# A change to a kernel

A Trainium2 kernel in raw Bass. Each change is traced through the code before it is run; then its result is given, and at the end why.

## The inputs

From the reference program:

~~~python
D_MODEL = 1024
BATCH = 1
SEQ = 2048
DEPTH = 1
DEC_BATCH = 1
DEC_SEQ = 64
PAST_LEN = 128
CHUNK = 64
ATTN_HEADS = 4
ATTN_HEAD_DIM = D_MODEL // 16
D_ATTN_QK = ATTN_HEADS * 2 * ATTN_HEAD_DIM
D_ATTN = ATTN_HEADS * 2 * ATTN_HEAD_DIM
REC_HEADS = 4
REC_KEY_DIM = D_MODEL // 8
REC_VAL_DIM = D_MODEL // 8
D_REC_K = REC_HEADS * REC_KEY_DIM
D_REC = REC_HEADS * REC_VAL_DIM
D_MIX = D_ATTN + D_REC
SPLIT_SIZES = (D_ATTN_QK, D_ATTN_QK, D_ATTN, D_ATTN, D_REC_K, D_REC_K, D_REC, D_REC)
PROJ_WIDTH = 2 * D_ATTN_QK + 2 * D_ATTN + 2 * D_REC_K + 2 * D_REC
Q_BLOCK = 128
EPS = 1e-6
ATTN_SCALE = ATTN_HEAD_DIM ** -0.5
kernel_name = 'hybrid_diffattn_hgrn2_streaming'
_drawn_inputs = setup_inputs
def setup_inputs(seed: int = 0) -> dict:
    key = jax.random.key(seed)
    ks = jax.random.split(key, 13)
    nrm = jax.random.normal
    f32 = jnp.float32
    return {
        'x_prompt': nrm(ks[0], (BATCH, SEQ, D_MODEL), f32),
        'x_sample': nrm(ks[1], (DEC_BATCH, DEC_SEQ, D_MODEL), f32),
        'cache_k': nrm(ks[2], (DEPTH, DEC_BATCH, PAST_LEN, ATTN_HEADS, 2 * ATTN_HEAD_DIM), f32),
        'cache_v': nrm(ks[3], (DEPTH, DEC_BATCH, PAST_LEN, ATTN_HEADS, 2 * ATTN_HEAD_DIM), f32),
        'state_h': 0.5 * nrm(ks[4], (DEPTH, DEC_BATCH, REC_HEADS, REC_KEY_DIM, REC_VAL_DIM), f32),
        'norm_g': 1.0 + 0.02 * nrm(ks[5], (DEPTH, D_MODEL), f32),
        'w_in': nrm(ks[6], (DEPTH, D_MODEL, PROJ_WIDTH), f32) * D_MODEL ** -0.5,
        'lambda_qk': 0.1 * nrm(ks[7], (DEPTH, 4, ATTN_HEAD_DIM), f32),
        'subln_g': 1.0 + 0.02 * nrm(ks[8], (DEPTH, 2 * ATTN_HEAD_DIM), f32),
        'rec_lb': 0.1 * nrm(ks[9], (DEPTH + 1, D_REC_K), f32),
        'rec_norm_g': 1.0 + 0.02 * nrm(ks[10], (DEPTH, REC_VAL_DIM), f32),
        'w_out': nrm(ks[11], (DEPTH, D_MIX, D_MODEL), f32) * D_MIX ** -0.5,
        'final_g': 1.0 + 0.02 * nrm(ks[12], (D_MODEL,), f32),
    }
def setup_inputs(seed=0):
    import zlib
    import numpy as np
    out = dict(_drawn_inputs(seed))
    spreads = {}
    factors = {}
    for name, (base, spread) in spreads.items():
        noise = np.random.default_rng([zlib.crc32(name.encode()), seed]).standard_normal(out[name].shape)
        drawn = base * np.exp(spread * noise) if base else spread * noise
        out[name] = jnp.asarray(drawn.astype(out[name].dtype))
    for name, factor in factors.items():
        out[name] = (out[name] * factor).astype(out[name].dtype)
    return out
~~~

## The kernel

This version passes the check below. Parts that the changes do not touch are left out, as marked.

~~~python
from contextlib import ExitStack
import numpy as np
import concourse.bass as bass
from concourse import mybir
P = 128
D_MODEL = 1024
SEQ = 2048
DEC = 64
PAST = 128
HEADS = 4
HD = 64
VD = 128
CHUNK = 64
KT = D_MODEL // P
PT = SEQ // P
NT = PT + 1
SAMPLE = NT - 1
# ... lines 18 to 29 left out
    return t if t < PT else CACHE_SLOT + 1
def keys_of(t):
    if t < PT:
        return 0, P * (t + 1)
    return CACHE_SLOT * P, PAST + DEC
def chunks_of(t):
    k0, n = keys_of(t)
    return [(k0 + c, min(512, n - c), c) for c in range(0, n, 512)]
def blocks_of(t, c):
    k0, w, _ = chunks_of(t)[c]
    return [(b, (k0 + b) // P, min(P, w - b)) for b in range(0, w, P)]
def slot3(t):
    return 2 if t == SAMPLE else t % 2
def lo_of(b, kt):
    before = 0 if b else 1
    if kt in LO_POOL:
        return "w_lo_pool", before * len(LO_POOL) + LO_POOL.index(kt) + 1
    return "w_lo_vec", before * (KT - len(LO_POOL)) + kt + 1 - sum(j < kt for j in LO_POOL)
def hi_of(b, kt):
    return (0 if b else KT) + kt + 1
NCH = sum(len(chunks_of(t)) for t in range(NT))
# ... lines 51 to 57 stand in the diff
def build(nc, x_prompt, x_sample, cache_k, cache_v, state_h, norm_g, w_in, lambda_qk, subln_g, rec_lb,
          rec_norm_g, w_out, final_g, y_prompt, y_sample, new_k_prompt, new_v_prompt, new_h_prompt,
          new_k_sample, new_v_sample, new_h_sample):
    f32, f32r, i32 = mybir.dt.float32, mybir.dt.float32r, mybir.dt.int32
    ALU, ACT, AX = mybir.AluOpType, mybir.ActivationFunctionType, mybir.AxisListType
    ctx = ExitStack()
    with ctx:
        def sb(name, shape, dt=f32):
            return ctx.enter_context(nc.sbuf_tensor(name, shape, dt))
        def ps(name):
            return ctx.enter_context(nc.psum_tensor(name, [P, 2, 512], f32))
        xs = nc.dram_tensor("xs", [NT, P, 2 * KT * P], f32).ap()
# ... lines 70 to 76 stand in the diff
        scores = sb("scores", [P, 2, SEQ])
        bias = sb("bias", [P, SEQ])
        at = sb("at", [P, 2, 512])
        qn = sb("qn", [P, 4, P])
        q2 = sb("q2", [P, 2, 2, P], f32r)
        kn = sb("kn", [P, 2, P])
        zz = sb("zz", [P, 2, P])
        ez = sb("ez", [P, 2, P])
        gate = sb("gate", [P, 3, 2, P])
        fb = sb("fb", [P, 3, P])
        rc = sb("rc", [P, 3, P])
        nb = sb("nb", [P, P])
        vr = sb("vr", [P, 3, P])
        lf = sb("lf", [P, P])
        qt = sb("qt", [P, P])
        kt_ = sb("kt_", [P, P])
        dd = sb("dd", [P, NX, P])
        xx = sb("xx", [P, NX, P])
        total = sb("total", [P, 3])
        kq = sb("kq", [P, 2, NS, P])
        kl, ql = kq[:, 0], kq[:, 1]
        masked = sb("masked", [P, NS - 1, P])
        causal = sb("causal", [P, NS - 1, P])
        st = sb("st", [P, P])
        kd = sb("kd", [P, P])
        state = sb("state", [P, P])
        state_s = sb("state_s", [P, P])
        mx = sb("mx", [P, 2, 2, P])
        junk = sb("junk", [P, 2 * P])
        junk_rows = (bias[:, D_MODEL:2 * D_MODEL],
                     dd[:, 0:8, :].rearrange("p a c -> p (a c)"))
        x_raw = (w_raw[:, 0, :], w_raw[:, 3, :])
        x_norm, x_gain = w_raw[:, 1, :], w_raw[:, 2, :]
        w_raw0 = ([scores[:, m, 1024 * a:1024 * a + 1024] for m in range(2) for a in range(2)]
                  + [vv[:, 8 * a:8 * a + 8, :].rearrange("p k c -> p (k c)") for a in range(2)]
                  + [bias[:, 1024 * a:1024 * a + 1024] for a in range(2)])
# ... lines 113 to 119 stand in the diff
        xn = vv[:, 0:2 * KT, :].rearrange("p (a k) c -> p a (k c)", a=2)
        kc = sb("kc", [P, 2, P])
        ident = sb("ident", [P, P])
        ones = sb("ones", [P, P])
        gains2 = sb("gains2", [P, 2, P])
        tables = (at[:, :, :].rearrange("p a c -> p (a c)").bitcast(i32), scores[:, 1, 1024:2048].bitcast(i32))
        lamv = masked[:, 0:2, :].rearrange("p a (b d) -> p (a b) d", b=2)
        lbr = sb("lbr", [P, 2, HEADS])
        lbw = sb("lbw", [P, 4, HEADS])
        lb = sb("lb", [P, HEADS])
        oml = sb("oml", [P, HEADS])
        lbh = sb("lbh", [P, 2])
        lam = sb("lam", [P, 6])
        half = sb("half", [P, 2])
        ssq = sb("ssq", [P, 2])
        ms = sb("ms", [P, 2])
        rs = sb("rs", [P, 2])
        tsq = sb("tsq", [P, 2])
        tms = sb("tms", [P, 2])
        trs = sb("trs", [P, 2])
        rsa = sb("rsa", [P, 1])
# ... lines 141 to 149 left out
        PER = dict(
            w_hi_ready=2 * KT, w_freed=2 * (KT - 1), proj_b=NT, proj_done=NT, a_evac=NT, b_evac=NT, qk_nat=NT, qk_hi=NT + 1,
# ... lines 152 to 166 left out
        S = {name: ctx.enter_context(nc.semaphore(name)) for name in list(PER) + [
            "x_in0", "x_in1", "gains_in", "const_in", *(f"raw_in{b}{kt}" for b in range(2) for kt in range(KT)), "xs_out0",
# ... lines 169 to 172 left out
            "apart", "f0_t", "f0_hi", "f0_lo", "fo_t", "fo_hi", "fo_lo", "fo_mm", "fo_add", "fo_sq", "fo_rs", "fo_y"]}
        def need(eng, h, name, n):
            eng.wait_ge(S[name], h * PER[name] + (PRIME.get(name, 0) + n))
        def apart(eng):
            eng.sem_inc(S["apart"], 1)
# ... lines 178 to 212 left out
        def _(sp):
            def raw_load(weights, b, kt):
                place = raw_piece(weights, b, kt)
                if weights is None:
                    sp.dma_start(place, w_out[0, kt * P:(kt + 1) * P, 512 * b:512 * b + 512]
                                 ).then_inc(S[f"raw_in{b}{kt}"], 16)
                else:
                    rows = w_in[0, kt * P:(kt + 1) * P, :].rearrange("p (g h c) -> p g h c", g=8, h=HEADS)
                    sp.dma_start(place.rearrange("p (g c) -> p g c", g=4),
                                 rows[:, 4 * b:4 * b + 4, bass.ds(weights, 1), :].rearrange("p g o c -> p g (o c)")
                                 ).then_inc(S[f"raw_in{b}{kt}"], 16)
# ... lines 224 to 241 left out
            for kt in range(2):
                raw_load(0, 1, kt)
            rows_load(1)
            for kt in range(2, KT):
                raw_load(0, 1, kt)
            for kt in range(KT):
                raw_load(0, 0, kt)
# ... lines 249 to 257 left out
            def mix_store(h, t):
                need(sp, h, "fin_done", t + 1)
                apart(sp)
                sp.dma_start(mix[t, :, :, bass.ds(h, 1), :].rearrange("p b o c -> p b (o c)"),
                             mx[:, t % 2, :, :]).then_inc(S[f"mix_out{t % 2}"], 16)
                if t == PT - 1:
                    sp.dma_start(new_h_prompt[0, 0, bass.ds(h, 1)].rearrange("o d v -> (o d) v"), state[:, :]
                                 ).then_inc(S["h_out"], 16)
            def sample_store(h):
                mix_store(h, SAMPLE)
                sp.dma_start(new_h_sample[0, 0, bass.ds(h, 1)].rearrange("o d v -> (o d) v"), state_s[:, :]
                             ).then_inc(S["hs_out"], 16)
            def load_heads(i, par):
                if not (isinstance(i, int) and i == 0):
                    sp.wait_ge(S["fo_t"], 2 * i + (par - 1))
                    apart(sp)
                sp.dma_start(heads_in[:, par, :],
                             mix[bass.ds(2 * i + par, 1)].rearrange("o p b h c -> (o p) (b h c)")
                             ).then_inc(S[f"mixin{par}"], 16)
            def head(h, last):
                def one_head(ap):
# ... lines 279 to 295 stand in the diff
                        sp.wait_ge(S[f"xs_out{t}"], 16 * XR_PER[t])
                    need(sp, h, "proj_done", done)
                    apart(sp)
                    x_load(t)
                for t in range(NT):
                    if first:
                        if t + 2 < NT:
                            rows_load(t + 2)
                        if t == 0:
                            xs_store(0)
                        if t < NT - 1:
                            xs_store(t + 1)
                    elif 1 <= t and t + 2 < NT:
                        need(sp, h, "proj_done", t)
                        apart(sp)
                        x_load(t + 2)
                    if t == 3:
                        if first:
                            need(sp, h, "proj_done", 1)
                        else:
                            need(sp, h - 1, "pv_done", NT)
                            apart(sp)
                            sp.wait_ge(S["hs_out"], 16 * h)
                            apart(sp)
                            need(sp, h - 1, "qk_t", NT + 1)
                        for d in range(2):
                            sp.dma_start(kc[:, :, HD * d:HD * d + HD],
                                         one_head(cache_k[0, 0]).rearrange("t (m e) -> t m e", m=2)
                                         ).then_inc(S["cache_in"], 16)
                        sp.dma_start(vv[:, CACHE_SLOT, :], one_head(cache_v[0, 0])).then_inc(S["cache_in"], 16)
                        sp.dma_start(state_s[:, :], state_h[0, 0, bass.ds(h, 1)].rearrange("o d v -> (o d) v")
                                     ).then_inc(S["cache_in"], 16)
                    if t == (SAMPLE - 1 if first else 2):
# ... lines 329 to 335 stand in the diff
                        need(sp, h, "proj_done", SAMPLE)
                        need(sp, h, "mix_out0", 16 * (EVEN - 1))
# ... lines 338 to 346 stand in the diff
                    r0, n = (t * P, P) if t < PT else (0, DEC)
                    sp.dma_start(one_head(ko[0, 0, r0:r0 + n]), kn[0:n, t % 2, :]).then_inc(S[f"k_out{t % 2}"], 16)
                    sp.dma_start(one_head(vo[0, 0, r0:r0 + n]), vv[0:n, slot_of(t), :]).then_inc(S["v_out"], 16)
# ... lines 350 to 357 stand in the diff
                        sample_store(h - 1)
            head(0, False)
            for h in range(1, HEADS - 1):
                head(h, False)
            head(HEADS - 1, True)
            def load_rows(i, par):
                sp.dma_start(rows_in[:, par, :], flat(x_rows[bass.ds(2 * i + par, 1)])
                             ).then_inc(S[f"rowsin{par}"], 16)
            def epi_store(i, par):
                sp.wait_ge(S["fo_y"], 2 * i + (par + 1))
                apart(sp)
                sp.dma_start(flat(y_rows[bass.ds(2 * i + par, 1)]), xn[:, par, :]).then_inc(S[f"y_out{par}"], 16)
            need(sp, HEADS - 1, "mix_out1", 16 * ODD)
            load_heads(1, 0)
            need(sp, HEADS - 1, "at_t", NCH - 1)
            for par in range(2):
                load_rows(0, par)
            need(sp, HEADS - 1, "neg_max", NT)
            sp.dma_start(gains[:, :], final_g.rearrange("(o d) -> o d", o=1).to_broadcast([P, D_MODEL])
                         ).then_inc(S["gains_in"], 16)
            load_heads(1, 1)
# ... lines 379 to 396 left out
            apart(sp)
            past(sp, "y_out1", 16 * ODD)
            apart(sp)
            need(sp, HEADS - 1, "k_out0", 16 * EVEN)
            apart(sp)
            need(sp, HEADS - 1, "k_out1", 16 * ODD)
            apart(sp)
            need(sp, HEADS - 1, "v_out", 16 * NT)
            apart(sp)
            need(sp, HEADS - 1, "h_out", 16)
            apart(sp)
            sp.wait_ge(S["hs_out"], 16 * HEADS)
            apart(sp)
        @block.tensor
        def _(pe):
# ... lines 412 to 414 left out
            def x_transposes(t):
# ... lines 416 to 420 left out
                for kt in range(KT):
# ... lines 422 to 425 left out
            def project(h, t, first):
                before = (h, t - 1) if t > 0 else None if first else (h - 1, SAMPLE)
# ... lines 428 to 430 left out
                if first:
# ... lines 432 to 435 left out
                steps = [(b, kt) for b in (1, 0) for kt in range(KT)]
                for b, kt in steps:
                    if kt == 0:
                        need(pe, h, ("a_evac", "pb_free")[b], t)
                    if b == 0 and kt == 6:
                        transpose_recurrence(h, t, first)
# ... lines 442 to 445 left out
                    if t == 0:
                        name, n = lo_of(b, kt)
                        need(pe, h, "w_hi_ready", hi_of(b, kt))
                        need(pe, h, name, n)
                    for part in range(2):
                        x = xr[:, slot, part, kt, :]
                        for w in ((w_hi, w_lo) if part == 0 else (w_hi,)):
                            last = mm(pab[:, b, :], x, w[:, kt, 512 * b:512 * b + 512],
                                      start=(kt == 0 and part == 0 and w is w_hi),
                                      stop=(kt == KT - 1 and part == 1))
                    if t == SAMPLE and kt < KT - 1:
                        last.then_inc(S["w_freed"], 1)
                    if b == 1 and kt >= 1:
                        if first and kt == (2 if t > 0 else KT - 1) and t < NT - 1:
# ... lines 460 to 462 left out
                    if b == 0 and kt == 0:
                        for c, m in units[KT - after:]:
                            qk(*before, c, m)
                    if kt == KT - 1:
                        last.then_inc(S[("proj_done", "proj_b")[b]], 1)
            def rec_scores(h, t):
# ... lines 469 to 479 left out
                apart(pe)
# ... lines 481 to 493 left out
            def attend(h, t, first, following):
# ... lines 495 to 500 left out
                if first and t + 2 < NT:
                    pe.wait_ge(S["x_lo"], t + 3)
                def transposes(c):
                    u = at_use(h, t, c)
                    need(pe, h, "t_evac", u - 1)
                    apart(pe)
                    need(pe, h, "combined", at_index[t, c] + 1)
                    apart(pe)
# ... lines 509 to 521 left out
                for c in range(len(chunks)):
# ... lines 523 to 526 left out
                    if c == len(chunks) - 1 and following:
                        transpose_qk(*following)
# ... lines 529 to 532 left out
            def transpose_recurrence(h, t, first):
                if first and t + 1 < NT:
# ... lines 535 to 567 left out
            def head(h, first):
                for t in range(NT):
                    project(h, t, first)
                    before = (h, t - 1) if t > 0 else None if first else (h - 1, SAMPLE)
                    if before:
                        attend(*before, first, (h, t))
# ... lines 574 to 585 left out
            def first_project():
                pe.wait_ge(S["fo_lo"], 1)
                need(pe, HEADS - 1, "a_evac", NT)
                for b, kt in [(b, kt) for b in (1, 0) for kt in range(KT)]:
# ... lines 590 to 593 left out
                    name, n = lo_of(b, kt)
                    need(pe, HEADS, "w_hi_ready", hi_of(b, kt))
                    need(pe, HEADS, name, n)
                    for part in range(2):
                        for w in ((w_hi, w_lo) if part == 0 else (w_hi,)):
                            last = mm(pab[:, b, :], xr[:, 0, part, kt, :], w[:, kt, 512 * b:512 * b + 512],
                                      start=(kt == 0 and part == 0 and w is w_hi),
                                      stop=(kt == KT - 1 and part == 1))
# ... lines 602 to 604 left out
            def epi_transposes(i, par):
# ... lines 606 to 608 left out
                for kt in range(KT):
# ... lines 610 to 612 left out
            def epi_project(i, par):
# ... lines 614 to 616 left out
                for kt in range(KT):
                    for part in range(2):
                        x = xr[:, par, part, kt, :]
                        for w in ((w_hi, w_lo) if part == 0 else (w_hi,)):
                            for b in range(2):
                                last = mm(bank[:, b, :], x, w[:, kt, 512 * b:512 * b + 512],
                                          start=(kt == 0 and part == 0 and w is w_hi),
                                          stop=(kt == KT - 1 and part == 1))
# ... lines 625 to 642 left out
        def _(act):
# ... lines 644 to 656 left out
            def split_weights(h, b, pieces):
                first = isinstance(h, int) and h < 0
                for kt in pieces:
                    if not first:
                        if kt < KT - 1:
                            need(act, h, "w_freed", (0 if b else KT - 1) + kt + 1)
                        else:
                            need(act, h, ("proj_done", "proj_b")[b], NT)
                    act.wait_ge(S[f"raw_in{b}{kt}"], (h + 1) * 16 + 16)
                    F(w_hi[:, kt, 512 * b:512 * b + 512], raw_piece(h + 1, b, kt), ACT.Copy
                      ).then_inc(S["w_hi_ready"], 1)
            x_square(0)
            split_weights(-1, 1, range(1))
            x_high(0)
            split_weights(-1, 1, range(1, 4))
            x_square(1)
            split_weights(-1, 1, range(4, KT))
            split_weights(-1, 0, range(KT))
# ... lines 675 to 741 left out
                  ).then_inc(S["qk_hi"], 1)
                if t == SAMPLE:
                    u = t_use["cache", t]
                    need(act, h, "qk_t", NT + 1)
                    s0 = CACHE_SLOT * P
                    F(kp[:, :, s0:s0 + P], tb[:, u % 2, 0:2 * P].rearrange("p (m c) -> p m c", m=2), ACT.Copy
                      ).then_inc(S["qk_hi"], 1)
            def softmax_exp(h, t):
                n = keys_of(t)[1]
                need(act, h, "neg_max", t + 1)
                for m in range(2):
                    last = F(scores[:, m, 0:n], scores[:, m, 0:n], ACT.Exp, bias=nmx[:, m:m + 1], scale=SCALE,
                             accum_out=sums[:, m:m + 1])
                last.then_inc(S["prob_ready"], 1)
            def decay_exp(h, t):
                need(act, h, "dist_ready", t + 1)
                if t > 0 or not (isinstance(h, int) and h == 0):
                    need(act, h, "k_decayed", t)
                    need(act, h, "q_decayed", t)
                F(xx[:, :, :], dd[:, :, :], ACT.Exp).then_inc(S["decay_ready"], 1)
            def head(h, first):
# ... lines 763 to 791 stand in the diff
                        copy_weights(*before, range(2, chunks))
                    copy_qk(h, t)
                    if before:
                        sum_squares(*before)
# ... lines 796 to 802 stand in the diff
                act.wait_ge(S[("f0_t", "fo_t")[part]], 1)
                F(xr[:, 0, 0, 4 * part:4 * part + 4, :].rearrange("p k c -> p (k c)"), pab[:, 1, :], ACT.Copy
                  ).then_inc(S[("f0_hi", "fo_hi")[part]], 1)
            def epi_hi(i, par):
                act.wait_ge(S["fo_t"], 2 * i + (par + 1))
                past(act, "fo_mm", 2 * i + (par - 1))
                F(xr[:, par, 0], tb[:, :, :], ACT.Copy).then_inc(S["fo_hi"], 1)
            def epi_square(i, par):
                past(act, "fo_add", 2 * i + (par + 1))
                F(junk_rows[par], rows_in[:, par, :], ACT.Square,
                  accum_out=tsq[:, par:par + 1]).then_inc(S["fo_sq"], 1)
            assert len(chunks_of(SAMPLE - 1)) == 4 and KT == 8
            head(0, True)
            for h in range(1, HEADS):
                head(h, False)
            softmax_exp(HEADS - 1, SAMPLE)
            epi_hi(0, 1)
            copy_decayed_keys(HEADS - 1, SAMPLE)
            copy_weights(HEADS - 1, SAMPLE, (0,))
            sum_squares(HEADS - 1, SAMPLE)
            epi_square(0, 0)
# ... lines 824 to 832 left out
        def _(dve):
# ... lines 834 to 838 left out
                setup[0] += 1
                ins.then_inc(S["vec_setup"], 1)
                dve.wait_ge(S["vec_setup"], setup[0])
            def x_normalise(t):
                dve.wait_ge(S["x_rs"], t + 1)
                stt(x_norm, x_raw[t % 2], trs[:, 0:1], x_gain, ALU.mult, ALU.mult).then_inc(S["x_rows"], 1)
            def x_low(t):
                dve.wait_ge(S["x_hi"], t + 1)
                tt(xr[:, t % XRING, 1].rearrange("p k c -> p (k c)"), tb[:, :, :].rearrange("p b c -> p (b c)"),
                   xr[:, t % XRING, 0].rearrange("p k c -> p (k c)").bitcast(f32), ALU.subtract
                   ).then_inc(S["x_lo"], 1)
            def split_weights(h, b, pieces):
                for kt in pieces:
                    need(dve, h + 1, "w_hi_ready", hi_of(b, kt))
                    half_ = slice(512 * b, 512 * b + 512)
                    tt(w_lo[:, kt, half_], raw_piece(h + 1, b, kt), w_hi[:, kt, half_].bitcast(f32), ALU.subtract
                       ).then_inc(S["w_lo_vec"], 1)
            v.memset(ones[:, :], 1.0)
            dve.wait_ge(S["gains_in"], 16)
            x_normalise(0)
            split_weights(-1, 1, (0,))
            x_low(0)
# ... lines 861 to 867 stand in the diff
                                       scalar=0.0, op0=ALU.mult, op1=ALU.add, accum_out=lam[:, j:j + 1]
                                       ).then_inc(S["lam_dots"], 1)
            setup_link(tt(lb[:, :], lbr[:, 0, :], lbr[:, 1, :], ALU.max))
            for r in range(2):
                tt(lbw[:, r, :], lbr[:, r, :], lb[:, :], ALU.subtract).then_inc(S["lb_shifted"], 1)
            dve.wait_ge(S["setup_exp"], 2)
            setup_link(tt(lam[:, 4:5], lam[:, 3:4], lam[:, 2:3], ALU.subtract))
            setup_link(v.tensor_scalar_add(lam[:, 5:6], lam[:, 4:5], -LAM_INIT))
            setup_link(tt(lb[:, :], lbw[:, 2, :], lbw[:, 3, :], ALU.add))
            setup_link(v.reciprocal(oml[:, :], lb[:, :]))
            setup_link(tt(lb[:, :], lbw[:, 2, :], oml[:, :], ALU.mult))
            setup_link(tt(oml[:, :], lbw[:, 3, :], oml[:, :], ALU.mult))
            setup_link(ts(gains2[:, 0, :], gains2[:, 0, :], 1.0 - LAM_INIT, None, ALU.mult))
            chain = [0]
            def link(h, ins):
                chain[0] += 1
                ins.then_inc(S["vec_chain"], 1)
                need(dve, h, "vec_chain", chain[0])
            def make_bias():
                dve.wait_ge(S["w_lo_pool"], LO_PER["w_lo_pool"])
                for part in range(2):
# ... lines 889 to 920 left out
            def recurrence_columns(h, t):
                need(dve, h, "b_evac", t + 1)
                ts(rc[:, 1, :], rc[:, 1, :], FMIN, None, ALU.max)
                tt(nb[:, :], pab[:, 1, 0:P], rc[:, 0, :], ALU.mult).then_inc(S["pb_free"], 1)
            def finish(h, t):
                need(dve, h, "rs_ready", t + 1)
                need(dve, h, "gates", t + 1)
                need(dve, h, f"mix_out{t % 2}", 16 * (t // 2))
                a = slot3(t)
                stt(mx[:, t % 2, 0, :], oar[:, 0, 0:P], rsa[:, 0:1], gate[:, a, 0, :], ALU.mult, ALU.mult)
                s = state if t < PT else state_s
                if t == 0:
                    need(dve, h, "h_out", 0)
                    v.tensor_copy(s[:, :], oar[:, 1, P:2 * P])
                else:
                    stt(s[:, :], s[:, :], total[:, a:a + 1], oar[:, 1, P:2 * P], ALU.mult, ALU.add)
                stt(mx[:, t % 2, 1, :], oar[:, 1, 0:P], rs[:, 1:2], gate[:, a, 1, :], ALU.mult, ALU.mult
                    ).then_inc(S["fin_done"], 1)
            def accumulate_decay(h, t):
                need(dve, h, "t_evac", rec_use(h, t) + 1)
                v.tensor_tensor_scan(dd[:, NX - 1, :], ones[:, :], lf[:, :], 0.0, ALU.mult, ALU.add
# ... lines 942 to 947 stand in the diff
                        u = qk_use["qk", t, c, m]
                        need(dve, h, "qk_done", qk_index[t, c, m] + 1)
                        if c > 0:
                            need(dve, h, "qk_free", u - 1)
                        apart(dve)
                        v.tensor_tensor_reduce(
                            out=scores[:, m, off:off + w], in0=qkb[:, u % 2, 0:w],
                            in1=bias[:, zero + off:zero + off + w], scale=1.0,
                            scalar=(mxs[:, m, c - 1:c] if c else -3e38), op0=ALU.add, op1=ALU.max,
                            accum_out=mxs[:, m, c:c + 1]).then_inc(S["qk_free"], 1)
                    if c == 0 and len(chunks) > 1:
                        finish(*before)
                    if c == 1:
                        apply_decay(h, t)
                need(dve, h, "qk_free", u + 1)
                ts(nmx[:, :], mxs[:, :, len(chunks) - 1], -SCALE, None, ALU.mult).then_inc(S["neg_max"], 1)
# ... lines 964 to 970 stand in the diff
                link(body, stt(cneg[:, :], sums[:, 0:1], rsum[:, 1:2], lam[:, 5:6], ALU.mult, ALU.mult))
                for _, w, off in chunks_of(t):
                    stt(scores[:, 0, off:off + w], scores[:, 1, off:off + w], cneg[:, 0:1], scores[:, 0, off:off + w],
                        ALU.mult, ALU.add).then_inc(S["combined"], 1)
            def apply_decay(h, t):
                at_last = P - 1 if t < PT else DEC - 1
                need(dve, h, "decay_ready", t + 1)
                v.tensor_copy(total[:, slot3(t):slot3(t) + 1], xx[:, NX - 1, at_last:at_last + 1])
                tt(kl[:, :, :], kt_[:, :].unsqueeze(1).to_broadcast([P, NS, P]), xx[:, 0:NS, :], ALU.mult
                   ).then_inc(S["k_decayed"], 1)
            def head(h, first):
                chain[0] = 0 if first else -2
                head_start(h)
                for t in range(NT):
                    before = (h, t - 1) if t > 0 else None if first else (h - 1, SAMPLE)
                    recurrence_columns(h, t)
                    if before:
                        sum_scores(*before)
                        combine(*before, h)
                    if first and t == 0:
                        x_low(1)
                    if t == SAMPLE and h == HEADS - 1:
                        first_lo(0)
                    if t == SAMPLE:
                        split_weights(h, 1, (0, 1))
                    accumulate_decay(h, t)
                    if t == SAMPLE:
                        split_weights(h, 1, (3,))
                    if first and t + 2 < NT:
                        x_normalise(t + 2)
# ... lines 1001 to 1007 stand in the diff
                    if t == SAMPLE:
# ... lines 1009 to 1015 stand in the diff
                dve.wait_ge(S[("f0_hi", "fo_hi")[part]], 1)
                blocks = slice(4 * part, 4 * part + 4)
                tt(xr[:, 0, 1, blocks, :].rearrange("p k c -> p (k c)"), pab[:, 1, :],
                   xr[:, 0, 0, blocks, :].rearrange("p k c -> p (k c)").bitcast(f32), ALU.subtract
                   ).then_inc(S[("f0_lo", "fo_lo")[part]], 1)
            def epi_lo(i, par):
                dve.wait_ge(S["fo_hi"], 2 * i + (par + 1))
                tt(xr[:, par, 1].rearrange("p k c -> p (k c)"), tb[:, :, :].rearrange("p b c -> p (b c)"),
                   xr[:, par, 0].rearrange("p k c -> p (k c)").bitcast(f32), ALU.subtract
                   ).then_inc(S["fo_lo"], 1)
            def epi_add(i, par):
                dve.wait_ge(S[f"rowsin{par}"], 16 * i + 16)
                apart(dve)
                dve.wait_ge(S["fo_mm"], 2 * i + (par + 1 + PRIME["fo_mm"]))
                rows = rows_in[:, par, :]
                tt(rows, (pab, qkb)[par][:, :, :].rearrange("p b c -> p (b c)"), rows, ALU.add
                   ).then_inc(S["fo_add"], 1)
            def epi_normalise(i, par):
                dve.wait_ge(S["fo_rs"], 2 * i + (par + 1))
                past(dve, f"y_out{par}", 16 * i)
                stt(xn[:, par, :], rows_in[:, par, :], trs[:, par:par + 1], gains[:, :],
# ... lines 1037 to 1062 left out
        def _(pool):
# ... lines 1064 to 1066 left out
            def setup_link(ins):
                setup[0] += 1
                ins.then_inc(S["pool_setup"], 1)
                pool.wait_ge(S["pool_setup"], setup[0])
            g.memset(half[:, :], -0.5)
            g.memset(ident[:, :], 0.0)
            setup_link(g.memset(causal[:, :, :], 1.0))
            g.affine_select(out=ident[:, :], in_=ident[:, :], compare_op=ALU.not_equal, fill=1.0, base=0,
                            pattern=[[-1, P]], channel_multiplier=1).then_inc(S["masks_ready"], 1)
            def row_scale(ready, signal, n, par):
                pool.wait_ge(S[ready], n)
                apart(pool)
                g.tensor_scalar(tms[:, par:par + 1], tsq[:, par:par + 1], 1.0 / D_MODEL, EPS, ALU.mult, ALU.add
                                ).then_inc(S[signal + "_mean"], 1)
                pool.wait_ge(S[signal + "_mean"], n)
                g.tensor_tensor(trs[:, par:par + 1], tms[:, par:par + 1], half[:, 0:1], ALU.pow
                                ).then_inc(S[signal], 1)
            def split_weights(h, b, pieces):
                for kt in pieces:
                    need(pool, h + 1, "w_hi_ready", hi_of(b, kt))
                    half_ = slice(512 * b, 512 * b + 512)
# ... lines 1088 to 1094 stand in the diff
            name, n = lo_of(0, 3)
            pool.wait_ge(S[name], n)
            for part in range(2):
                g.iota(tables[part], pattern=[[-2, 1024]], base=2 * (SEQ - P - 1024 * part),
                       channel_multiplier=2).then_inc(S["table_ready"], 1)
            def keep(out, pattern, base, step):
                return g.affine_select(out=out, in_=out, compare_op=ALU.is_ge, fill=0.0, base=base,
                                       pattern=pattern, channel_multiplier=step)
            for j, size in enumerate((BASE,) + tuple(2 * s for s in HALVES)):
                nblk = P // size
                out = causal[:, j, :].rearrange("p (b r) -> p b r", b=nblk)
                setup_link(keep(out, [[-size, nblk], [0, size]], 0, 1))
                if j == 0:
                    setup_link(keep(out, [[size, nblk], [1, size]], 0, -1))
                else:
                    setup_link(keep(out, [[size, nblk], [0, size]], size // 2 - 1, -1))
                    setup_link(keep(out, [[0, nblk], [1, size]], -(size // 2), 0))
            chain = [0]
            def link(h, ins):
                chain[0] += 1
                ins.then_inc(S["pool_chain"], 1)
                need(pool, h, "pool_chain", chain[0])
            def gates(h, t):
# ... lines 1118 to 1120 left out
            def apply_decay(h, t):
                need(pool, h, "decay_ready", t + 1)
                g.tensor_tensor(ql[:, :, :], qt[:, :].unsqueeze(1).to_broadcast([P, NS, P]), xx[:, NX - NS:NX, :],
                                ALU.mult).then_inc(S["q_decayed"], 1)
            def head_scales(h, t, body):
                need(pool, h, "sumsq", t + 1)
                apart(pool)
# ... lines 1128 to 1130 left out
            def exponents(h, t):
                n = P if t < PT else DEC
                need(pool, h, "cum_ready", t + 1)
                cum = dd[:, NX - 1, :]
                sub = ALU.subtract
                for j, s in enumerate(HALVES):
                    c = cum.rearrange("p (b a r) -> p b a r", a=2, r=s)
                    o = dd[:, 2 + j, :].rearrange("p (b a r) -> p b a r", a=2, r=s)
                    ref = c[:, :, 0, s - 1:s].to_broadcast([P, P // (2 * s), s])
                    g.tensor_tensor(o[:, :, 0, :], ref, c[:, :, 0, :], sub)
                    g.tensor_tensor(o[:, :, 1, :], c[:, :, 1, :], ref, sub)
                c = cum.rearrange("p (b r) -> p b r", r=BASE)
                ref = c[:, :, 1:2].to_broadcast([P, P // BASE, BASE])
                g.tensor_tensor(dd[:, 1, :].rearrange("p (b r) -> p b r", r=BASE), ref, c, sub)
                g.tensor_tensor(dd[:, NX - 2, :].rearrange("p (b r) -> p b r", r=BASE), c, ref, sub)
                g.tensor_tensor(dd[:, 0, 0:n], cum[:, n - 1:n].to_broadcast([P, n]), cum[:, 0:n], sub
                                ).then_inc(S["dist_ready"], 1)
            def head(h, first):
                chain[0] = 0 if first else -2
                for t in range(NT):
                    before = (h, t - 1) if t > 0 else None if first else (h - 1, SAMPLE)
# ... lines 1152 to 1158 stand in the diff
                    if before:
                        head_scales(*before, h)
                    apply_decay(h, t)
                    gates(h, t)
                    if t == SAMPLE:
                        split_weights(h, 0, LO_POOL)
            head(0, True)
            for h in range(1, HEADS):
                head(h, False)
            head_scales(HEADS - 1, SAMPLE, HEADS - 1)
            assert chain[0] == PER["pool_chain"]
            with pool.Fori(0, PAIRS) as i:
                for par in range(2):
                    row_scale("fo_sq", "fo_rs", 2 * i + (par + 1), par)
            row_scale("fo_sq", "fo_rs", NT, 0)
_INS = ["x_prompt", "x_sample", "cache_k", "cache_v", "state_h", "norm_g", "w_in", "lambda_qk", "subln_g", "rec_lb",
        "rec_norm_g", "w_out", "final_g"]
_OUTS = [(1, SEQ, D_MODEL), (1, DEC, D_MODEL), (1, 1, SEQ, HEADS, 2 * HD), (1, 1, SEQ, HEADS, VD),
         (1, 1, HEADS, VD, VD), (1, 1, DEC, HEADS, 2 * HD), (1, 1, DEC, HEADS, VD), (1, 1, HEADS, VD, VD)]
# ... lines 1178 to 1184 stand in the diff
        arrays[f"in_{name}"] = a
        args.append(nc.dram_tensor(f"in_{name}", a.shape, mybir.dt.from_np(a.dtype), kind="ExternalInput").ap())
    for i, shape in enumerate(_OUTS):
        args.append(nc.dram_tensor(f"out_{i}", shape, mybir.dt.float32, kind="ExternalOutput").ap())
    build(nc, *args)
    r = run_bass_kernel_spmd(nc, [arrays], core_ids=[0])
    return tuple(r.results[0][f"out_{i}"] for i in range(len(_OUTS)))
~~~

## The check

Each version is built for the chip and then run in the instruction-level simulator with its race detector on. The run must end, and the outputs must be finite and agree with the reference within bounds. A version can fail by a data race, a semaphore race, a deadlock, NaN or inf, wrong values, a read of memory that it has not written, or a refusal by the build. The simulator fills memory that was never written with NaN and refuses most reads of bytes that still belong to an earlier tile. The race detector takes semaphore waits and drains, with what follows from them, as order. Queue order serves between TensorE's matmuls and transposes, except in the row-tile case below; on another engine it does not order a compute instruction's write after an earlier compute instruction's read, whatever the distance. It also counts as data races, when nothing orders them, two engines on one PSUM bank and 32-partition quadrant, reads included; two matmuls from different row tiles of one tiling mode into one bank and quadrant; and two Pool instructions in which different Q7 cores both read or both write the same 16 partitions, the cores being counted from each operand's start partition. A wait on an engine's compute instruction covers its earlier compute instructions. Most reads of SBUF or PSUM bytes last written under another tensor's name are refused, padding included.

## Change 1, to the kernel above

~~~diff
--- before.py
+++ after.py
@@ -51,7 +51,7 @@
 T_USES = NCH + 2 * NT + 1
 QK_USES = 2 * NCH + 2 * NT
 XRING = 3
-LO_POOL = (2, 6)
+LO_POOL = (2, 4, 6)
 LO_PER = dict(w_lo_vec=2 * (KT - len(LO_POOL)), w_lo_pool=2 * len(LO_POOL))
 EVEN, ODD = (NT + 1) // 2, NT // 2
 PAIRS = PT // 2
@@ -70,7 +70,7 @@
         mix = nc.dram_tensor("mix", [NT, P, 2, HEADS, VD], f32).ap()
         w_hi = sb("w_hi", [P, KT, 1024], f32r)
         w_lo = sb("w_lo", [P, KT, 1024], f32r)
-        w_raw = sb("w_raw", [P, 4, 1024])
+        w_raw = sb("w_raw", [P, 8, 1024])
         xr = sb("xr", [P, XRING, 2, KT, P], f32r)
         kp = sb("kp", [P, 2, SLOTS * P], f32r)
         vv = sb("vv", [P, SLOTS, VD])
@@ -113,7 +113,7 @@
         w_halves = w_raw[:, :, :].rearrange("p s (a c) -> p (s a) c", a=2)
         def raw_piece(weights, b, kt):
             first = isinstance(weights, int) and weights == 0
-            return w_raw0[kt][:, 512 * b:512 * b + 512] if first else w_halves[:, kt, :]
+            return w_raw0[kt][:, 512 * b:512 * b + 512] if first else w_halves[:, KT * (1 - b) + kt, :]
         gains = bias[:, 0:D_MODEL]
         heads_in = xr[:, 2].rearrange("p a k c -> p a (k c)").bitcast(f32)
         rows_in = scores[:, :, SEQ - D_MODEL:SEQ]
@@ -279,17 +279,12 @@
                     return ap[:, bass.ds(h, 1), :].rearrange("t o d -> t (o d)")
                 first = isinstance(h, int) and h == 0
                 following = None if last else h + 1
-                def raw_ahead(kt):
+                def raw_ahead(b, kt):
                     if not first:
-                        name, n = lo_of(0, kt)
+                        name, n = lo_of(b, kt)
                         need(sp, h, name, n)
                         apart(sp)
-                    raw_load(following, 1, kt)
-                def raw_behind(kt):
-                    name, n = lo_of(1, kt)
-                    need(sp, h + 1, name, n)
-                    apart(sp)
-                    raw_load(following, 0, kt)
+                    raw_load(following, b, kt)
                 def ahead_load(h, done, t):
                     assert (done - 1) % XRING == t
                     if first:
@@ -329,7 +324,10 @@
                         if first:
                             sp.wait_ge(S["x_t"], NT)
                         for kt in range(KT):
-                            raw_ahead(kt)
+                            raw_ahead(1, kt)
+                    if t == 5:
+                        for kt in range(KT):
+                            raw_ahead(0, kt)
                     if not last and t >= NT - 2:
                         ahead_load(h, t, 2 if t == NT - 2 else 0)
                     if t == SAMPLE and last:
@@ -338,9 +336,6 @@
                         load_heads(0, 0)
                         need(sp, h, "mix_out1", 16 * (ODD - 1))
                         load_heads(0, 1)
-                    if t == SAMPLE:
-                        for kt in range(2):
-                            raw_behind(kt)
                     need(sp, h, "a_evac", t + 1)
                     apart(sp)
                     ko, vo = (new_k_prompt, new_v_prompt) if t < PT else (new_k_sample, new_v_sample)
@@ -350,8 +345,6 @@
                     if t == SAMPLE:
                         if not last:
                             ahead_load(h, NT, 1)
-                        for kt in range(2, KT):
-                            raw_behind(kt)
                     if t > 0:
                         mix_store(h, t - 1)
                     elif not first:
@@ -763,29 +756,31 @@
                 chain[0] = 0
                 for t in range(NT):
                     before = (h, t - 1) if t > 0 else None if first else (h - 1, SAMPLE)
+                    if t == SAMPLE:
+                        split_weights(h, 1, range(6))
                     recurrence_columns(h, t)
+                    if t == SAMPLE:
+                        split_weights(h, 1, (6, 7))
                     if before:
                         softmax_exp(*before)
                     if first and t + 2 < NT:
                         x_square(t + 2)
                     if t == SAMPLE and h == HEADS - 1:
                         first_hi(0)
-                    if t == SAMPLE:
-                        split_weights(h, 1, (0, 1))
                     if before:
                         copy_decayed_keys(*before)
                     if t == 0:
                         need(act, h, "head_set", 1)
                     copy_recurrence(h, t)
                     if t == SAMPLE:
-                        split_weights(h, 1, (2, 3))
+                        split_weights(h, 0, (0, 1))
                     chunks = len(chunks_of(before[1])) if before else 0
                     attention_columns(h, t, lambda c: copy_weights(*before, (c,)) if c < chunks else None)
                     if t == SAMPLE:
                         for c in range(4):
                             if c >= 2:
                                 copy_weights(h, t - 1, (c,))
-                            split_weights(h, 1, (4 + c,))
+                            split_weights(h, 0, (2 + c,))
                         if h == HEADS - 1:
                             first_hi(1)
                     elif before:
@@ -796,7 +791,7 @@
                     decay_exp(h, t)
                     gate_sigmoids(h, t)
                     if t == SAMPLE:
-                        split_weights(h, 0, range(KT))
+                        split_weights(h, 0, (6, 7))
                     if first and t + 2 < NT:
                         x_high(t + 2)
             def first_hi(part):
@@ -861,7 +856,7 @@
             split_weights(-1, 1, (1, 3))
             x_normalise(1)
             split_weights(-1, 1, (4, 5, 7))
-            split_weights(-1, 0, (0, 1, 3, 4, 5, 7))
+            split_weights(-1, 0, (0, 1, 3, 5, 7))
             dve.wait_ge(S["const_in"], 80)
             for j in range(2):
                 v.tensor_tensor_reduce(out=nb[:, HD * j:HD * j + HD], in0=lamv[:, 2 * j, :], in1=lamv[:, 2 * j + 1, :], scale=1.0,
@@ -942,6 +937,8 @@
                                      ).then_inc(S["cum_ready"], 1)
             def biased_scores(h, t, before):
                 chunks = chunks_of(t)
+                if t == SAMPLE:
+                    apply_decay(h, t)
                 zero = SEQ - P - P * (t if t < PT else 1)
                 for c, (_, w, off) in enumerate(chunks):
                     for m in range(2):
@@ -964,7 +961,8 @@
                 if len(chunks) == 1:
                     if before:
                         finish(*before)
-                    apply_decay(h, t)
+                    if t < SAMPLE:
+                        apply_decay(h, t)
             def combine(h, t, body):
                 need(dve, h, "prob_ready", t + 1)
                 link(body, v.reciprocal(rsum[:, :], sums[:, :]))
@@ -1001,7 +999,7 @@
                     if first and t == 0:
                         make_bias()
                     if t == SAMPLE:
-                        split_weights(h, 1, (4, 5, 7))
+                        split_weights(h, 1, (5, 7))
                     if t == SAMPLE and h == HEADS - 1:
                         first_lo(1)
                     split_qk(h, t)
@@ -1009,7 +1007,7 @@
                         split_weights(h, 0, (0, 1, 3))
                     biased_scores(h, t, before)
                     if t == SAMPLE:
-                        split_weights(h, 0, (4, 5, 7))
+                        split_weights(h, 0, (5, 7))
                     if first and t + 2 < NT:
                         x_low(t + 2)
             def first_lo(part):
@@ -1088,7 +1086,7 @@
                     g.tensor_tensor(w_lo[:, kt, half_], raw_piece(h + 1, b, kt), w_hi[:, kt, half_].bitcast(f32),
                                     ALU.subtract).then_inc(S["w_lo_pool"], 1)
             row_scale("x_sq", "x_rs", 1, 0)
-            split_weights(-1, 1, (2,))
+            split_weights(-1, 1, (2, 4))
             row_scale("x_sq", "x_rs", 2, 0)
             split_weights(-1, 1, (6,))
             split_weights(-1, 0, LO_POOL)
@@ -1152,7 +1150,7 @@
                     if first and t + 2 < NT:
                         row_scale("x_sq", "x_rs", t + 3, 0)
                     if t == SAMPLE:
-                        split_weights(h, 1, (2,))
+                        split_weights(h, 1, (2, 4))
                     exponents(h, t)
                     if t == SAMPLE:
                         split_weights(h, 1, (6,))
@@ -1178,7 +1176,7 @@
 def kernel(**inputs):
     import concourse.bacc as bacc
     from concourse.bass_utils import run_bass_kernel_spmd
-    nc = bacc.Bacc("TRN2", target_bir_lowering=False, num_devices=1)
+    nc = bacc.Bacc("TRN2", target_bir_lowering=False, num_devices=1, dynamic_dma_scratch_size=1024)
     arrays, args = {}, []
     for name in _INS:
         a = np.ascontiguousarray(inputs[name])
~~~

### Trace

1. The hunks, in order:
- `LO_POOL` becomes `(2, 4, 6)`: `LO_PER` goes from 12/4 to `w_lo_vec=10`, `w_lo_pool=6`, and `lo_of` changes.
- `w_raw` grows from 4 to 8 rows, 16 KiB more per partition.
- `raw_piece`: b=1 uses `w_halves` 0..7, b=0 uses 8..15.
- SP: `raw_ahead(b, kt)` waits on `lo_of(b, kt)`; `raw_behind` and its waits go.
- SP: b=0 loads move to `t == 5` (`raw_in0{kt}`); both `raw_behind` calls are removed.
- ACT: `split_weights` at SAMPLE moves earlier (`w_freed`, `proj_b`, `proj_done`, `w_hi_ready`).
- DVE prologue: b=0 pieces become `(0, 1, 3, 5, 7)`; the context line `split_weights(-1, 1, (4, 5, 7))` stays.
- DVE: `apply_decay` at SAMPLE moves to the top of `biased_scores`.
- DVE head: kt=4 is dropped for both b.
- Pool: kt=4 is added for b=1, in prologue and head.
- `dynamic_dma_scratch_size=1024`.

2. Space. Does the larger `w_raw` fit? With 224 KiB active and the scratch taken as 1024 B per partition, the limit is about 228,200 B. In KiB: `w_hi`, `w_lo`, `w_raw` 96; `xr` 24; `kp` 18 and `vv` 9 (SLOTS = 18 inferred, its line is left out); `scores`, `bias`, `at` 28; `qn` to `kt_` 16.5; `st` to `gains2` 8. That is 199.5 KiB = 204288 B. `exponents` suggests NX = NS + 2, so `dd`, `xx`, `kq`, `masked`, `causal` take 3·NS + 1 KiB. The passing version had 183.5 KiB plus this under about 208, so NS ≤ 7, at most 22528 B. The total is 226816 B, leaving about 1,400 B for the small column tensors. It is tight, and the printed lines show no overflow.

3. Raw loads. For b=0 the index `KT * 1 + kt` is 8..15, rows 4..7 of `w_raw`. `x_raw`, `x_norm` and `x_gain` use rows 0..3, so head 0's loads at t=5 touch none of them. Can the second increment of `raw_in0{kt}` meet ACT's first wait of 16? SP passes `need(sp, h, "proj_done", 1)` at t=3, which follows PE's `w_hi_ready` waits, which follow ACT's wait; the two loads stay apart. For h ≥ 1 each load waits on `lo_of(b, kt)` of head h, the last reader of that piece, provided the count means what `lo_of` says. Step 4 tests that.

4. Counting `w_lo_vec`. `lo_of` gives, for b=1: kt 0→1, 1→2, 3→3, 5→4, 7→5; for b=0: kt 0→6, 1→7, 3→8, 5→9, 7→10. Pool for b=1: 2→1, 4→2, 6→3. The DVE prologue issues `(0,)`, `(1, 3)`, `(4, 5, 7)`, then `(0, 1, 3, 5, 7)`. Its increments are therefore: (1,0)=1, (1,1)=2, (1,3)=3, (1,4)=4, (1,5)=5, (1,7)=6, (0,0)=7, (0,1)=8, (0,3)=9, (0,5)=10, (0,7)=11. That is 11 against `w_lo_vec=10`. The passing code had 6 + 6 = 12, equal to its constant, so the mismatch is new: DVE still does (1,4), which now belongs to Pool. In the heads DVE issues (0,1), (3,), (5,7), (0,1,3), (5,7), which is 10, so the surplus of one never goes away.

5. Two writers of `w_lo[:, 4, 512:1024]`. Do Pool and DVE race on it? Pool runs `split_weights(-1, 1, (2, 4))`, then `row_scale("x_sq", "x_rs", 2, 0)`. DVE runs `x_normalise(1)` with `dve.wait_ge(S["x_rs"], t + 1)`, value 2, before `(4, 5, 7)`. A wait on a Pool instruction covers Pool's earlier ones, so DVE's write follows Pool's, and both write the same values. This pair is ordered.

6. PE's read of the same bytes. In `project(0, 0, True)`, b=1, PE waits `need(pe, h, "w_hi_ready", hi_of(b, kt))` and `need(pe, h, name, n)`. At kt=3 that is `w_lo_vec` ≥ 3; at kt=4 it is `w_hi_ready` ≥ 5 and `w_lo_pool` ≥ 2. Then `mm(pab[:, b, :], x, w[:, kt, 512 * b:512 * b + 512])` with `w_lo` reads piece (1,4). DVE's write of it is increment 4 of `w_lo_vec`, later than anything PE has waited on through that semaphore. Does another printed wait reach it? ACT's first five `w_hi_ready` increments follow `x_high(0)`, `x_square(1)` and the raw loads; ACT's copies with `first` true wait only on `raw_in`. DVE's `x_low(0)` precedes the write, and `x_low(1)` comes in the head. In the other direction DVE has waited only on `gains_in` ≥ 16, `x_hi` ≥ 1, `x_rs` ≥ 2 and `w_hi_ready` ≥ 5, none of which follows this matmul. Lines 428 to 435 and 442 to 445 are left out. On the printed lines the DVE write and the PE read are unordered.

7. Order of discovery. If DVE writes first, the pair is complete at PE's kt=4 matmul. If PE reads first, it then stops at kt=5 on `w_lo_vec` ≥ 4, which is exactly that DVE write, so the pair is complete before kt=5 starts. At kt=5 the value 4 covers (1,4) only, so the read of `w_lo[:, 5, 512:1024]` is unordered with its one writer and could meet unwritten bytes. The same slip holds at kt=7 (5 covers (1,5)) and for each b=0 DVE piece. All these come after the kt=4 pair.

8. Other users of the count. Pool's `lo_of(0, 3)` wait is now 8, reached after (0,1). The `iota` into `tables[1]`, `scores[:, 1, 1024:2048]`, is `w_raw0[3]`, which DVE's (0,3) subtraction still reads: a further unordered pair. SP's `raw_ahead` for h ≥ 1 is short by one piece as well; for h=1, b=1, kt=0 the value 11 is already met by the prologue. These lie later in the run.

9. ACT at SAMPLE. The copies are issued b=1 0..5, 6, 7, then b=0 0, 1, 2..5, 6, 7, matching `hi_of`. Each keeps its `w_freed` wait (b=1: kt+1; b=0: 8+kt) or, for kt=7, `proj_b`/`proj_done` at NT. Could waiting for `w_freed` 6 ahead of `recurrence_columns` block PE? PE's b=1 steps need `pb_free` of the tile before; the work interleaved at lines 460 to 462 is left out, so no cycle shows. It would arise at tile 16 at the earliest.

10. `apply_decay` at SAMPLE. `keys_of(16)` has 192 keys, one chunk, so it still runs once per tile. It keeps `need(dve, h, "decay_ready", t + 1)`, writes `total[:, 2]`, and now precedes `finish(h, 15)`, which reads `total[:, 1]`; the columns differ. Pool's new operands are SBUF only, which is legal for it.

11. Weighing. Steps 6 and 7 give an unordered DVE write and PE read of `w_lo[:, 4, 512:1024]` in the first projection, on every schedule. It ranks above the possible unwritten read at kt=5, the `tables[1]` pair and the SP loads. Each `w_lo_vec` value comes from one engine in sequence, so a semaphore race is less likely as the first report. A refusal for space is the small remaining risk. The forecast is a data race.

Verdict before the run: it fails with a data race (chance of passing: 3 in 100).

### Result

The version failed with a data race.

~~~text
RaceCondition: Single-core race (core 0)
WRITE(w_lo) without proper synchronization with prior op READ(w_lo) which is PE instruction #22, but this WRITE is only synchronized with PE instructions through #8.
Prior Instruction I-1129 :  PE Matmult out=[dt.float32@pab_set+512:[[1024, 128], [1, 512]]] in=[dt.float32r@w_lo_set+4608:[[8192, 128], [1, 512]], dt.float32r@xr_set+512:[[6144, 128], [1, 128]]] start_tensor_calc=False stop_tensor_calc=False tile_size=(128, 128) tile_position=(0, 0) 
Current Instruction I-13985 : DVE TensorTensor wait:S[w_hi_ready]>=5 out=[dt.float32r@w_lo_set+4608:[[8192, 128], [1, 512]]] in=[dt.float32@vv_set+512:[[2304, 128], [1, 512]], dt.float32@w_hi_set+4608:[[8192, 128], [1, 512]]] op=AluOpType.subtract  update:S[w_lo_vec]++1
~~~

## Trying a fix

Steps 4 to 6 found it: DVE's write at `w_lo_set+4608`, piece (1,4), is the kt=4 subtraction kept in the prologue; it conflicts with PE's Matmult #22, while DVE is synchronized only through PE #8. Pool now owns that piece, so DVE must drop it.

~~~diff
--- before.py
+++ after.py
@@ -856,5 +856,5 @@
             split_weights(-1, 1, (1, 3))
             x_normalise(1)
-            split_weights(-1, 1, (4, 5, 7))
+            split_weights(-1, 1, (5, 7))
             split_weights(-1, 0, (0, 1, 3, 5, 7))
             dve.wait_ge(S["const_in"], 80)
~~~

DVE's prologue then gives 5 + 5 = 10 increments, equal to `w_lo_vec=10`, and piece (1,4) has Pool as its one writer. The PE waits, Pool's wait of 8 before `iota` and the SP waits regain their pieces. No space changes. The remaining risk is at SAMPLE: `apply_decay` now precedes `finish`, so reuse of `kl` likely rests on `decay_ready` following ACT's `sum_squares`, and ACT's earlier copies could hide a deadlock. Both look ordered. Chance of passing: 86 in 100.

The patched version passed the check.

The pass confirms that the second write of piece (1,4) was the fault and that, in the simulator, neither a deadlock nor a race over `kl` lay behind it; the patched version was not run on a chip. The patch cures the fault: it adds no wait and gives up no part of the change, since Pool keeps kt=4. The `kl` reasoning was a guess at left-out lines, marked likely. The printed lines show no other place to mend.

## Why change 1 failed

The rule is the checker's: a write needs a semaphore path from an earlier read on another engine; that VectorE and Pool are ordered with each other does not supply it. In the kernel before the change the same VectorE write was increment 4 of `w_lo_vec`, the value that `lo_of(1, 4)` gave TensorE, so the read waited for it.

A chip could be harmed, depending on timing (not run). The reported write likely repeats Pool's values, but by the code the surplus increment lets the kt=5 wait, value 4, pass before `w_lo[:, 5, 512:1024]` is written, and the Trainium skill, "Trainium Architecture — The Big Picture", states that engines synchronise only through semaphores.

The trace in hindsight. Steps 4 and 6 decided it: the surplus increment, and TensorE waiting at kt=4 on `w_hi_ready` ≥ 5 and `w_lo_pool` ≥ 2, with no wait for VectorE's write of that piece. The message shows TensorE reading first, step 7's second case. Step 2 rested on inferred SLOTS and NX; `vv_set+512:[[2304, 128], ...]` gives 2304/128 = 18 slots, and the build accepted the space. Step 6 rested on left-out TensorE lines; the message shows that they order nothing here. It is wrong that ScalarE's first five `w_hi_ready` increments follow `x_high(0)` and `x_square(1)`: the first precedes both and the next three precede `x_square(1)`. The fifth, the one that counts at kt=4, follows both, so the conclusion stands. The further faults of steps 7 and 8 come from the surplus increment; with the count restored in the patched version they are absent. Step 9's doubt over a cycle closes for the simulator, as the patched version keeps the ScalarE order.

To carry over. When a constant such as `LO_POOL` moves a piece of work from one engine to another, check every hand-written piece list, prologue included. Count each engine's increments against the per-head constant and against the value that the index function gives each waiter.
